# A change to a kernel

A Trainium2 kernel in Tile. Each change is traced through the code before it is run; then its result is given, and at the end why.

## The inputs

From the reference program:

~~~python
D_MODEL = 1024
BATCH = 1
SEQ = 1024
DEPTH = 2
HEAD_DIM = 64
GRID_W = 64
NA_HEADS = 4
SW_HEADS = 6
SW_KV_HEADS = 2
AX_HEADS = 6
AX_KV_HEADS = 2
MIX_WIDTH = (NA_HEADS + SW_HEADS + AX_HEADS) * HEAD_DIM
NA_WIN_ROWS = 8
NA_WIN_COLS = 16
SW_RADIUS = 128
BLOCK = 128
T5_BUCKETS = 32
T5_MAX_DIST = 128
ROPE_THETA = 10000.0
FFN_HIDDEN = ((8 * D_MODEL + 3 * 256 - 1) // (3 * 256)) * 256
IN_SPLITS = (NA_HEADS * HEAD_DIM, NA_HEADS * HEAD_DIM, NA_HEADS * HEAD_DIM,
             SW_HEADS * HEAD_DIM, SW_KV_HEADS * HEAD_DIM, SW_KV_HEADS * HEAD_DIM,
             AX_HEADS * HEAD_DIM, AX_KV_HEADS * HEAD_DIM, AX_KV_HEADS * HEAD_DIM)
IN_WIDTH = sum(IN_SPLITS)
GROUP_WIDTHS = (NA_HEADS * HEAD_DIM, SW_HEADS * HEAD_DIM, AX_HEADS * HEAD_DIM)
EPS = 1e-6
NEG_INF = -1e30
kernel_name = "hybrid_parallel_heads_encoder"
_drawn_inputs = setup_inputs
def setup_inputs(seed: int = 0) -> dict:
    key = jax.random.key(seed)
    ks = jax.random.split(key, 18)
    D = D_MODEL
    L = DEPTH
    F = FFN_HIDDEN
    def nrm(k, shape, scale):
        return jax.random.normal(k, shape, jnp.float32) * scale
    return {
        "x": nrm(ks[0], (BATCH, SEQ, D), 1.0),
        "c": nrm(ks[1], (BATCH, D), 1.0),
        "w_mod": nrm(ks[2], (L, D, 6 * D), 0.5 * D ** -0.5),
        "b_mod": nrm(ks[3], (L, 6 * D), 0.01),
        "g_attn": 1.0 + nrm(ks[4], (L, D), 0.01),
        "w_in": nrm(ks[5], (L, D, IN_WIDTH), D ** -0.5),
        "rpb_na": nrm(ks[6], (L, NA_HEADS, 2 * NA_WIN_ROWS - 1, 2 * NA_WIN_COLS - 1), 0.1),
        "sink_sw": nrm(ks[7], (L, SW_HEADS), 0.5),
        "t5_table": nrm(ks[8], (T5_BUCKETS, SW_HEADS), 0.1),
        "gq_ax": 1.0 + nrm(ks[9], (L, HEAD_DIM), 0.01),
        "gk_ax": 1.0 + nrm(ks[10], (L, HEAD_DIM), 0.01),
        "g_group": 1.0 + nrm(ks[11], (L, MIX_WIDTH), 0.01),
        "w_o": nrm(ks[12], (L, MIX_WIDTH, D), MIX_WIDTH ** -0.5),
        "g_ffn": 1.0 + nrm(ks[13], (L, D), 0.01),
        "w_gu": nrm(ks[14], (L, D, 2 * F), D ** -0.5),
        "w_down": nrm(ks[15], (L, F, D), F ** -0.5),
        "g_final": 1.0 + nrm(ks[16], (D,), 0.01),
    }
def setup_inputs(seed=0):
    import zlib
    import numpy as np
    out = dict(_drawn_inputs(seed))
    spreads = {}
    factors = {'g_attn': 8.0,
     'rpb_na': 6.647,
     'sink_sw': 8.0,
     't5_table': 7.348,
     'gq_ax': 8.0,
     'gk_ax': 8.0,
     'g_group': 8.0,
     'g_ffn': 8.0,
     'g_final': 5.791}
    for name, (base, spread) in spreads.items():
        noise = np.random.default_rng([zlib.crc32(name.encode()), seed]).standard_normal(out[name].shape)
        drawn = base * np.exp(spread * noise) if base else spread * noise
        out[name] = __import__('jax').numpy.asarray(drawn.astype(out[name].dtype))
    for name, factor in factors.items():
        out[name] = (out[name] * factor).astype(out[name].dtype)
    return out
~~~

## The kernel

This version passes the check below. Parts that the changes do not touch are left out, as marked.

~~~python
from contextlib import ExitStack
import numpy as np
import concourse.bass as bass
from concourse import mybir
from concourse._compat import with_exitstack
from concourse.masks import make_identity
F32 = mybir.dt.float32
F32R = mybir.dt.float32r
AF = mybir.ActivationFunctionType
ALU = mybir.AluOpType
AX = mybir.AxisListType
PSUM = bass.MemoryType.PSUM
DRAM = bass.MemoryType.DRAM
P = 128
D = 1024
S = 1024
KC = D // P
H = 512
FF = 2816
NF = FF // P
EPS = 1e-6
# ... lines 22 to 29 stand in the diff
    return ap.to_broadcast(shape)
# ... lines 31 to 37 stand in the diff
            kw["space"] = space
            if space == PSUM:
                kw.pop("side")
        cm = tc.tile_pool(**kw)
        p = cm.__enter__()
        return cm, p
    def close(cm):
        cm.__exit__(None, None, None)
    cp = ctx.enter_context(tc.tile_pool(name="const", bufs=1))
    wp = ctx.enter_context(tc.tile_pool(name="weights", bufs=1))
    dp = ctx.enter_context(tc.tile_pool(name="dram", bufs=1, space=DRAM))
    ident = cp.tile([P, P], F32, name="ident")
# ... lines 50 to 52 left out
    ones = cp.tile([P, 1], F32, name="ones")
    dve.memset(ones, 1.0)
    epst = cp.tile([P, 1], F32, name="epst")
    dve.memset(epst, EPS)
    condT = cp.tile([P, KC], F32, name="condT")
# ... lines 58 to 61 left out
    xd = dp.tile([P, KC, S], F32, name="xd")
    qkd = dp.tile([8, 2, 2, 64, S], F32, name="qkd")
    zAd = dp.tile([4, P, 23, 64], F32, name="zAd")
    skA = [dp.tile([64, 1860], F32, name=f"skA{l}") for l in range(2)]
    skB = dp.tile([6, P, 512], F32, name="skB")
    biasB = dp.tile([6, P, 384], F32, name="biasB")
    def stage():
        return wp.tile([P, 1024], F32, name="wst", tag="wst", bufs=2)
    def parts(t, a):
        return t if a == 1 else t.rearrange("p (a b) -> p a b", a=a)
    def split_tile(st, a=1, hl=None, eng=None):
        pl, tag, bufs = hl or (wp, "whl", 8)
        hi = pl.tile([P, 1024], F32R, name="whi", tag=tag, bufs=bufs)
        lo = pl.tile([P, 1024], F32R, name="wlo", tag=tag, bufs=bufs)
        act.copy(hi, st)
        (eng or pool).tensor_tensor(out=lo, in0=st, in1=f32(hi), op=ALU.subtract)
        return parts(hi, a), parts(lo, a)
    def split_w(src, a=1, hl=None, eng=None):
        st = stage()
        for dst, s in src(parts(st, a)):
            sp.dma_start(dst, s)
        return split_tile(st, a, hl, eng)
    def w_in_src(l, cols, kp):
        def src(v):
            rows = A["w_in"][l, 2 * kp * P : (2 * kp + 2) * P, :]
            rows = rows.rearrange("(k p) n -> p k n", p=P)
            o = 0
            for a, b in cols:
                yield v[:, :, o : o + b - a], rows[:, :, a:b]
                o += b - a
        return src
    C_COLS = [(1408, 1920)]
    V_COLS = [(512, 768), (1280, 1408), (1920, 2048)]
# ... lines 95 to 98 left out
    def w_rows(w, r0, hl=None):
        return split_w(lambda v: [(v, w[r0 : r0 + P, :])], 1, hl)
    def mm3(ps, ah, al, bh, bl, first, last):
        pe.matmul(ps, ah, bh, start=first, stop=False)
        pe.matmul(ps, al, bh, start=False, stop=False)
        pe.matmul(ps, ah, bl, start=False, stop=last)
    def mod_finish(l, g, ps, cols=slice(0, 8)):
# ... lines 106 to 117 left out
    def mod_step(l, g, k, acc, shared):
        st = (
            wp.tile([P, 1024], F32, name="wmt", tag="whl", bufs=8) if shared else stage()
        )
        sp.dma_start(st, A["w_mod"][l, k * P : (k + 1) * P, g * 1024 : (g + 1) * 1024])
        ck = condT[:, k : k + 1]
        if k == 0:
            dve.tensor_scalar(out=acc, in0=st, scalar1=ck, scalar2=None, op0=ALU.mult)
        else:
            dve.scalar_tensor_tensor(
                out=acc, in0=st, scalar=ck, in1=acc, op0=ALU.mult, op1=ALU.add
            )
    def mod_columns(l, g, acc, psp, tag="mm"):
        ps = psp.tile([P, 512], F32, name="ps_mod", tag=tag)
        for n in range(8):
            pe.matmul(
                ps[:, n : n + 1], acc[:, n * P : (n + 1) * P], ones, start=True, stop=True
            )
        mod_finish(l, g, ps[:, 0:8])
    def acc_tile():
        return cp.tile([P, 1024], F32, name="acc", tag="acc")
    todo = [(0, g) for g in (2, 3, 4, 5)] + [(1, g) for g in range(6)]
    going = [0, None]
    def mod_next(psp, shared=False):
        if not todo:
# ... lines 143 to 156 stand in the diff
        for n in range(KC):
            if n == 0:
                act.activation(ssq, xt[:, n, c], AF.Square)
                continue
            sq = ntp.tile([P, H], F32, name="sq", tag="sq", bufs=2)
            act.activation(sq, xt[:, n, c], AF.Square)
            (eng or dve).tensor_tensor(out=ssq, in0=ssq, in1=sq, op=ALU.add)
        return ssq
    def rstd_cols(ssqs, width, nt, sp_, psp, tag="mm"):
        ps = psp.tile([P, 512], F32, name="ps_st", tag=tag)
        for j in range(nt):
            for i, s in enumerate(ssqs):
                pe.matmul(
                    ps[:, j : j + 1],
                    s[:, j * P : (j + 1) * P],
                    ones,
                    start=(i == 0),
                    stop=(i == len(ssqs) - 1),
                )
        r = sp_.tile([P, 8], F32, name="rstd", tag="rstd", bufs=2)
        act.activation(r[:, :nt], ps[:, :nt], AF.Sqrt, bias=epst, scale=1.0 / width)
        dve.reciprocal(r[:, :nt], r[:, :nt])
        return r
    def spread(r, j0, psp, tag="mm"):
        ps = psp.tile([P, 512], F32, name="ps_r", tag=tag)
        for j in range(4):
            pe.transpose(
                ps[:, j * P : (j + 1) * P], bc(r[:, j0 + j : j0 + j + 1], [P, P]), ident
            )
        return ps
    def h_chunk(ntp, rows, xt, half, n, l, o, sh0, hh, hl, on_pool):
        c = slice(half * H, (half + 1) * H)
        t = ntp.tile([P, H], F32, name="nt", tag="nt", bufs=3)
        sh = mods[l][:, sh0 + n : sh0 + n + 1]
        dve.scalar_tensor_tensor(
            out=t, in0=xt[:, n, c], scalar=gsc[l][:, o + n : o + n + 1], in1=rows,
            op0=ALU.mult, op1=ALU.mult,
        )
        act.activation(hh[:, n, c], t, AF.Identity, bias=sh)
        if on_pool:
            pool.tensor_scalar(
                out=t, in0=t, scalar1=1.0, scalar2=sh, op0=ALU.mult, op1=ALU.add
            )
            pool.tensor_tensor(out=hl[:, n, c], in0=t, in1=f32(hh[:, n, c]), op=ALU.subtract)
        else:
            dve.scalar_tensor_tensor(
                out=hl[:, n, c], in0=t, scalar=sh, in1=f32(hh[:, n, c]),
                op0=ALU.add, op1=ALU.subtract,
            )
    def norm_h(ntp, psp, xt, half, l, o, sh0, hh, hl):
        ssq = square_sum(ntp, xt, half)
        rows = spread(rstd_cols([ssq], D, 4, ntp, psp), 0, psp)
        for n in range(KC):
            h_chunk(ntp, rows, xt, half, n, l, o, sh0, hh, hl, n % 2)
    ps_cm, psl = open_pool("ps0", bufs=8, space=PSUM)
    x_cm, xp = open_pool("x", side="left")
    xt = xp.tile([P, KC, S], F32, name="xt")
    h_cm, hp = open_pool("h", side="right")
# ... lines 215 to 293 stand in the diff
            mm3(
# ... lines 295 to 306 stand in the diff
        sp.dma_start(
            skA[l], bc(A["rpb_na"][l].rearrange("h i d -> (h i d)")[None, :], [64, 1860])
        )
    close(st_cm)
    for l in range(2):
        last_layer = l == 1
# ... lines 313 to 341 stand in the diff
            ts_ = slice(t * P, (t + 1) * P)
            ps = psl.tile([P, 512], F32, name="ps_c", tag="mm")
            for k in range(KC):
# ... lines 345 to 361 stand in the diff
                out=q,
                in0=ps.rearrange("p (h d) -> p h d", h=8),
                in1=bc(r8[:, :, None], [P, 8, 64]),
# ... lines 365 to 372 stand in the diff
            q5 = q.rearrange("p h (a b f) -> p h a b f", a=2, b=2)
            t5_ = t2.rearrange("p h (a b f) -> p h a b f", a=2, b=2)
            s4 = cst[:, 1, :].rearrange("p (a b f) -> p a b f", a=2, b=2)
            for b in range(2):
                pool.tensor_tensor(
                    out=t5_[:, :, :, b, :],
                    in0=q5[:, :, :, 1 - b, :],
# ... lines 380 to 398 stand in the diff
            for g in range(2):
                pq = psl.tile([P, 4, P], F32R, name="pq", tag="mm")
                for i in range(4):
# ... lines 402 to 419 stand in the diff
            for k in range(KC):
                wh, wl = wV[k // 2]
                mm3(ps, hh[:, k, ts_], hl[:, k, ts_], wh[:, k % 2], wl[:, k % 2], k == 0, k == 7)
            return ps
        def v_split(t, ps):
            p3 = ps.rearrange("p (h d) -> p h d", h=8)
            act.copy(vs[:, t, :, 0:64], p3)
# ... lines 427 to 438 stand in the diff
            oneh = ct.tile([32, 512], F32R, name="oneh")
# ... lines 440 to 487 stand in the diff
                    z[hf * 64 : hf * 64 + 64],
                    bass.AP(
                        tensor=skA[l].tensor,
                        offset=skA[l].offset + 15 + h * 465 + 31 * (1 - hf),
                        ap=[[1859, 64], [31, 14], [1, 64]],
                    ),
                )
# ... lines 495 to 509 stand in the diff
                    mm3(ps, wh[:, k], wl[:, k], hh[:, k, c], hl[:, k, c], k == 0, k == 7)
                o = ab.tile([P, 2, H], F32, name="qko", tag="qko", bufs=2)
                ob = ab.tile([P, H], F32R, name="qkh", tag="qkh", bufs=2)
                act.activation(o[:, 0, :], ps, AF.Copy, scale=-0.125 if isq else 1.0)
                act.activation(ob, ps, AF.Copy, scale=-0.125 if isq else 1.0)
                dve.tensor_tensor(
                    out=o[:, 1, :], in0=o[:, 0, :], in1=f32(ob), op=ALU.subtract
                )
                if l == 0:
                    mod_next(psl, shared=True)
                for j in range(2):
                    sp.dma_start(
                        qkd[oc, j, :, :, c].rearrange("z p t -> p z t"),
                        o[j * 64 : j * 64 + 64],
                    )
        close(ab_cm)
        close(h_cm)
        close(ps_cm)
        y_cm, yp = open_pool("y", side="right")
        y = yp.tile([P, 8, S], F32, name="y")
        at_cm, atp = open_pool("att", side="right")
        psS_cm, psS = open_pool("psS", bufs=2, space=PSUM)
        psT_cm, psT = open_pool("psT", bufs=PS_T, space=PSUM)
        psV_cm, psV = open_pool("psV", bufs=4 - PS_T, space=PSUM)
        edge = [
            atp.tile([P, 2, 2, 256], F32R, name="edge", tag="edge", bufs=2) for _ in range(2)
# ... lines 536 to 564 left out
        class Pair:
            def __init__(self, row, vh, p):
                self.row, self.vh, self.p = row, vh, p
                self.rs = rs_tile()
# ... lines 569 to 585 left out
            def combine(self):
                r0 = (self.row % 2) * 64
                o0 = 64 - r0
                half = self.p // 2
                t = atp.tile([P, H], F32, name="cmb", tag="cmb", bufs=1)
                act.copy(t[r0 : r0 + 64], self.pvt[o0 : o0 + 64])
                dve.tensor_tensor(
                    out=y[r0 : r0 + 64, self.row // 2, half * H : (half + 1) * H],
                    in0=self.pvt[r0 : r0 + 64],
                    in1=t[r0 : r0 + 64],
                    op=ALU.add,
                )
        open_pv = [None]
# ... lines 599 to 606 stand in the diff
                j = 2 * self.p + c
                s = psS.tile([P, 1024], F32, name="sC", tag="S")
                for kb in range(2):
                    ks = slice(kb * 512, (kb + 1) * 512)
# ... lines 611 to 624 left out
            def turn(self, c):
# ... lines 626 to 628 left out
                for kb in range(2):
                    T = t_tile()
                    for i in range(4):
                        kc = kb * 4 + i
                        pe.transpose(T[:, i, :], self.pr[c][:, kc * P : (kc + 1) * P], ident)
                    split_pt(T, self.pt[kb][0][:, :, cc], self.pt[kb][1][:, :, cc])
            def pv(self, part):
                self.products(
                    [
                        (kb * 4 + i, self.pt[kb][0][:, i, :], self.pt[kb][1][:, i, :])
                        for kb in range(2)
                        for i in range(4)
# ... lines 641 to 661 stand in the diff
            def __init__(self, h, p, head):
                super().__init__(h, h, p)
                self.hd = head
                self.inner = p in (1, 2)
                self.pr = [None, None]
            def qk(self, c):
                rs, z, j = self.rs, self.hd.z, 2 * self.p + c
                s = psS.tile([P, 2, 512], F32, name="sA", tag="S")
                pr = self.pr[c] = pr_tile()
                if self.inner:
                    k0 = P * (j - 2)
                    parts = [(s[:, 0, :288], k0, 288), (s[:, 1, :288], k0 + 288, 288)]
# ... lines 674 to 679 left out
                else:
                    parts = [(s[:, 0, :], 0 if self.p == 0 else 512, 512)]
# ... lines 682 to 695 left out
                act.activation(
                    pw, pw, AF.Exp, bias=rs[:, c : c + 1], scale=-1.0,
                    accum_out=rs[:, 2 + c : 3 + c],
# ... lines 699 to 701 left out
            def turn(self, c):
# ... lines 703 to 712 left out
                if c and self.inner:
# ... lines 714 to 716 left out
                    pe.transpose(T[:, 1, :], self.pr[1][:, 512:640], ident)
# ... lines 718 to 720 left out
            def pv(self, part):
                k0 = {0: 0, 1: 1, 2: 3, 3: 4}[self.p]
                movs = [(k0 + i, self.pt[0][:, i, :], self.pt[1][:, i, :]) for i in range(4)]
                if self.inner:
                    e = self.e
                    movs.append((k0 - 1, e[:, 0, 0, :], e[:, 1, 0, :]))
                    movs.append((k0 + 4, e[:, 0, 1, :], e[:, 1, 1, :]))
# ... lines 728 to 735 stand in the diff
                sp.dma_start(self.z, biasB[h])
        class PairB(Pair):
            def __init__(self, h, p, group, head):
                super().__init__(4 + h, 4 + h // 3, p)
                self.gr, self.hd, self.h = group, head, h
                self.left, self.right = p > 0, p < 3
            def qk(self, c):
                rs, p = self.rs, self.p
                sk = sinkc[:, l * 6 + self.h : l * 6 + self.h + 1]
                if c == 0:
                    self.s = psS.tile([P, 2, 512], F32, name="sB", tag="S")
# ... lines 747 to 764 left out
                act.activation(
                    pr[:, c, a : b + 1], pr[:, c, a : b + 1], AF.Exp, bias=rs[:, c : c + 1],
                    scale=-1.0, accum_out=rs[:, 2 + c : 3 + c],
# ... lines 768 to 807 left out
        def norm_sum(chunks, ss, last):
            n = chunks[last]
            for half in range(2):
# ... lines 811 to 814 left out
                sq = atp.tile([P, H], F32, name="gsq", tag="cmb", bufs=1)
                act.activation(sq, y[:, n, c], AF.Square)
                pool.tensor_tensor(out=ss[:, c], in0=ss[:, c], in1=sq, op=ALU.add)
        def norm_scale(chunks, r):
            for half in range(2):
                c = slice(half * H, (half + 1) * H)
                ps = spread(r, 4 * half, psT, tag="T")
                rb = atp.tile([P, H], F32, name="rb", tag="rb", bufs=2)
# ... lines 823 to 827 left out
        for h in range(6):
            for p in range(4):
                stream.append((lambda h=h, p=p: PairC(h, p), None))
        for h in range(4):
            for p in range(4):
                stream.append((lambda h=h, p=p: PairA(h, p, heads["A", h]), None))
        for h in range(6):
            for p in range(4):
                stream.append(
                    (lambda h=h, p=p: PairB(h, p, heads["G", h // 3], heads["B", h]), None)
                )
# ... lines 839 to 847 stand in the diff
        norms = {
            23: ((5, 6, 7), 384.0), 39: ((0, 1), 256.0), 63: ((2, 3, 4), 384.0),
# ... lines 850 to 888 left out
        ps_cm, psl = open_pool("ps1", bufs=8, space=PSUM)
        x_cm, xp = open_pool("x", side="left")
        xt = xp.tile([P, KC, S], F32, name="xt")
# ... lines 892 to 896 left out
        for half, pl in ((0, y0p), (1, y1p)):
            yhl.append([pl.tile([P, 8, H], F32R, name=f"yhl{half}{i}") for i in range(2)])
        korder = (5, 6, 7, 0, 1, 2, 3, 4)
        for half in range(2):
            c = slice(half * H, (half + 1) * H)
            for k in korder:
                g = vec[:, 64 + k : 65 + k]
                act.activation(yhl[half][0][:, k, :], y[:, k, c], AF.Copy, scale=g)
                dve.scalar_tensor_tensor(
                    out=yhl[half][1][:, k, :], in0=y[:, k, c], scalar=g,
                    in1=f32(yhl[half][0][:, k, :]), op0=ALU.mult, op1=ALU.subtract,
                )
        def residual(ps, n, c, g0):
            dve.scalar_tensor_tensor(
                out=xt[:, n, c], in0=ps, scalar=mod[:, g0 + n : g0 + n + 1], in1=xt[:, n, c],
                op0=ALU.mult, op1=ALU.add,
            )
        pss = [psl.tile([P, 512], F32, name="ps_o", tag="mm") for _ in range(8)]
# ... lines 915 to 921 stand in the diff
                    pss[n], wh[:, ns], wl[:, ns], yhl[0][0][:, k, :], yhl[0][1][:, k, :],
                    ki == 0, ki == 7,
                )
        for n in range(KC):
            residual(pss[n], n, slice(0, H), 16)
        close(y0_cm)
        close(y_cm)
        h_cm, hp = open_pool("h2", side="right")
        hh = hp.tile([P, KC, S], F32R, name="hh2")
        hl = hp.tile([P, KC, S], F32R, name="hl2")
        nt_cm, ntp = open_pool("nt", side="right")
        for n in range(KC):
            wh, wl = w_cols(w_o, n * P)
            ps = psl.tile([P, 512], F32, name="ps_o", tag="mm")
            for ki, k in enumerate(korder):
                mm3(ps, wh[:, k], wl[:, k], yhl[1][0][:, k, :], yhl[1][1][:, k, :], ki == 0, ki == 7)
            residual(ps, n, slice(H, S), 16)
        for half in range(2):
            norm_h(ntp, psl, xt, half, l, 8, 24, hh, hl)
# ... lines 941 to 956 left out
        def gu_block(b):
# ... lines 958 to 967 left out
            order = [(0, 0), (0, 1), (1, 0), (1, 1)]
            if b == 0:
                order = [(0, 0), (1, 0), (0, 1), (1, 1)]
# ... lines 971 to 973 left out
        def down(b, gs, ws, half):
            c = slice(half * H, (half + 1) * H)
            for n in range(KC):
                ns = slice(n * P, (n + 1) * P)
                ps = psl.tile([P, 512], F32, name="ps_d", tag="mm")
                for i in range(2):
                    mm3(
                        ps, ws[i][0][:, ns], ws[i][1][:, ns], gs[i][0][:, c], gs[i][1][:, c],
                        i == 0, i == 1,
                    )
                residual(ps, n, c, 40)
        NB = NF // 2
        prev = None
        for b in range(NB):
            gs = gu_block(b)
            if prev is not None and b < NB - 1:
                ws = []
                for i in range(2):
                    ws.append(w_rows(w_down, (2 * prev[0] + i) * P, (ffp, "wd", 4)))
                    mod_next(psl)
                for half in range(2):
                    down(*prev, ws, half)
            elif prev is not None:
# ... lines 997 to 1003 left out
        for half in range(2):
# ... lines 1005 to 1007 left out
        if not last_layer:
            h_cm, hp = open_pool("h", side="right")
            hh = hp.tile([P, KC, S], F32R, name="hh")
            hl = hp.tile([P, KC, S], F32R, name="hl")
# ... lines 1012 to 1018 left out
    for half in range(2):
        ssq = square_sum(ntp, xt, half)
# ... lines 1021 to 1078 left out
def kernel(**inputs):
# ... lines 1080 to 1083 left out
    arrays, A, C = {}, {}, {}
# ... lines 1085 to 1087 left out
        A[name] = nc.dram_tensor(
            f"in_{name}_dram", a.shape, mybir.dt.from_np(a.dtype), kind="ExternalInput"
        ).ap()
    for name, a in _constants().items():
        arrays[f"const_{name}_dram"] = a
        C[name] = nc.dram_tensor(
# ... lines 1094 to 1100 left out
~~~

## The check

Each version is built for the chip and then run in the instruction-level simulator with its race detector on. The run must end, and the outputs must be finite and agree with the reference within bounds. A version can fail by a data race, a semaphore race, a deadlock, NaN or inf, wrong values, a read of memory that it has not written, or a refusal by the build. The simulator fills memory that was never written with NaN and refuses most reads of bytes that still belong to an earlier tile. Tile gives a tile its slot at its first write; tiles of one tag take their slots in the order in which the code first writes them, while other ready work may be reordered; a deadlock over slots is found when the kernel is built.

## Change 1, to the kernel above

~~~diff
--- before.py
+++ after.py
@@ -22,8 +22,14 @@
 MASKED = 1e30
 BIG = 3.0e38
 PS_T = 3
-class Ctx:
-    pass
+class InOrder:
+    def __init__(self, tc, engine):
+        self.tc, self.engine = tc, engine
+    def __getattr__(self, name):
+        op = getattr(self.engine, name)
+        def issue(*args, **kwargs):
+            return self.tc.keep_in_program_order(op(*args, **kwargs))
+        return issue
 def f32(ap):
     return ap.bitcast(F32)
 def bc(ap, shape):
@@ -31,7 +37,9 @@
 @with_exitstack
 def trunk(ctx: ExitStack, tc, A, C, out, dbg=None):
     nc = tc.nc
-    pe, act, dve, pool, sp = nc.tensor, nc.scalar, nc.vector, nc.gpsimd, nc.sync
+    pe, act, dve, pool, sp = (
+        InOrder(tc, e) for e in (nc.tensor, nc.scalar, nc.vector, nc.gpsimd, nc.sync)
+    )
     def open_pool(name, bufs=1, side="left", space=None):
         kw = dict(name=name, bufs=bufs, side=side, reuse_waits="tile")
         if space is not None:
@@ -143,14 +151,17 @@
             return
         l, g = todo[0]
         k = going[0]
+        if k == KC:
+            if psp is None:
+                return
+            mod_columns(l, g, going[1], psp)
+            todo.pop(0)
+            going[0] = 0
+            return mod_next(psp, shared)
         if k == 0:
             going[1] = cp.tile([P, 1024], F32, name="acc", tag="acc")
         mod_step(l, g, k, going[1], shared)
         going[0] += 1
-        if k == KC - 1:
-            mod_columns(l, g, going[1], psp)
-            todo.pop(0)
-            going[0] = 0
     def square_sum(ntp, xt, half, eng=None):
         ssq = ntp.tile([P, H], F32, name="ssq", tag="ssq", bufs=2)
         c = slice(half * H, (half + 1) * H)
@@ -215,79 +226,112 @@
     hh = hp.tile([P, KC, S], F32R, name="hh")
     hl = hp.tile([P, KC, S], F32R, name="hl")
     st_cm, stp = open_pool("start", side="right")
-    c8 = stp.tile([KC, P], F32, name="c8")
-    sp.dma_start(c8, A["c"][0].rearrange("(k p) -> k p", p=P))
-    act.activation(c8, c8, AF.Silu)
-    pst = psl.tile([P, 512], F32, name="pst", tag="mm")
-    pe.transpose(pst[:, :KC], c8, ident[:KC, :KC])
-    dve.tensor_copy(condT, pst[:, :KC])
-    for l in range(2):
+    s2_cm, stp2 = open_pool("start2", side="left")
+    def x_load(half):
+        xn = []
+        for j in range(4):
+            t = stp.tile([P, D], F32, name="xn", tag="xn", bufs=4)
+            r0 = half * H + j * P
+            sp.dma_start(t, A["x"][0, r0 : r0 + P, :])
+            xn.append(t)
+        return xn
+    def x_rms(half, xn):
+        r = stp2.tile([P, 4], F32, name="rx", tag="rx", bufs=2)
+        for j in range(4):
+            junk = stp.tile([P, D], F32, name="junk", tag="junk", bufs=1)
+            act.activation(junk, xn[j], AF.Square, accum_out=r[:, j : j + 1])
+        act.activation(r, r, AF.Sqrt, bias=epst, scale=1.0 / D)
+        dve.reciprocal(r, r)
+        ps = spread(r, 0, psl)
+        rb = stp2.tile([P, H], F32, name="rb", tag="rb", bufs=2)
+        act.copy(rb, ps)
+        return rb
+    def x_turn(half, xn, ns):
+        c = slice(half * H, (half + 1) * H)
+        for n in ns:
+            ps = psl.tile([P, 512], F32, name="ps_x", tag="mm")
+            for i in range(4):
+                pe.transpose(
+                    ps[:, i * P : (i + 1) * P], xn[i][:, n * P : (n + 1) * P], ident
+                )
+            if n % 2:
+                act.copy(xt[:, n, c], ps)
+            else:
+                dve.tensor_copy(xt[:, n, c], ps)
+    def load_vecs(l):
         v = stp.tile([72, P], F32, name="v72", tag="v72", bufs=2)
-        sp.dma_start(v[0:48], A["b_mod"][l].rearrange("(k p) -> k p", p=P))
-        sp.dma_start(v[48:56], A["g_attn"][l].rearrange("(k p) -> k p", p=P))
-        sp.dma_start(v[56:64], A["g_ffn"][l].rearrange("(k p) -> k p", p=P))
-        sp.dma_start(v[64:72], A["g_group"][l].rearrange("(k p) -> k p", p=P))
+        pool.dma_start(v[0:48], A["b_mod"][l].rearrange("(k p) -> k p", p=P))
+        pool.dma_start(v[48:56], A["g_attn"][l].rearrange("(k p) -> k p", p=P))
+        pool.dma_start(v[56:64], A["g_ffn"][l].rearrange("(k p) -> k p", p=P))
+        pool.dma_start(v[64:72], A["g_group"][l].rearrange("(k p) -> k p", p=P))
+        return v
+    def turn_vecs(l, v):
         pst = psl.tile([P, 512], F32, name="pst", tag="mm")
         pe.transpose(pst[:, :72], v, ident[:72, :72])
         dve.tensor_copy(vecs[l], pst[:, :72])
-    def x_load(half):
-        xn = []
-        for j in range(2):
-            t = stp.tile([P, 2, D], F32, name="xn", tag="xn", bufs=3)
-            r0 = half * H + j * 2 * P
-            sp.dma_start(t, A["x"][0, r0 : r0 + 2 * P, :].rearrange("(i p) d -> p i d", p=P))
-            xn.append(t)
-        return xn
-    def x_turn(half, xn):
-        for n in range(KC):
-            ps = psl.tile([P, 512], F32, name="ps_x", tag="mm")
-            for i in range(4):
-                pe.transpose(
-                    ps[:, i * P : (i + 1) * P], xn[i // 2][:, i % 2, n * P : (n + 1) * P], ident
-                )
-            if n % 2 and half == 0:
-                dve.tensor_copy(xt[:, n, half * H : (half + 1) * H], ps)
-            else:
-                act.copy(xt[:, n, half * H : (half + 1) * H], ps)
-        return square_sum(stp, xt, half, pool if half else dve)
-    def x_rows(ssq):
-        ps = spread(rstd_cols([ssq], D, 4, stp, psl), 0, psl)
-        rb = stp.tile([P, H], F32, name="rb", tag="rb", bufs=2)
-        act.copy(rb, ps)
-        return rb
-    rows = [x_rows(x_turn(0, x_load(0))), None]
-    T0 = 4
-    pssC = [psl.tile([P, 512], F32, name="ps_c", tag="mm") for _ in range(T0)]
-    wC = []
-    for n in range(KC):
-        gm = stp.tile([P, KC, 2, P], F32, name="gm", tag="gm", bufs=2)
+    def gm_load(n):
+        gm = stp.tile([P, KC, 2, P], F32, name="gm", tag="gm", bufs=3)
         for g in range(2):
             c0 = g * 1024 + n * P
             sp.dma_start(
                 gm[:, :, g, :], A["w_mod"][0, :, c0 : c0 + P].rearrange("(k p) n -> p k n", p=P)
             )
-        if n % 2 == 0:
-            wC.append(split_w(w_in_src(0, C_COLS, n // 2), 2))
-        if n == 3:
-            xn1 = x_load(1)
+        return gm
+    def gemv_block(n, gm):
         ga = stp.tile([P, 2 * P], F32, name="ga", tag="ga", bufs=2)
+        gb = stp.tile([P, 3, 2 * P], F32, name="gb", tag="gb", bufs=1)
         for k in range(KC):
             src = gm[:, k, :, :].rearrange("p g n -> p (g n)")
             ck = condT[:, k : k + 1]
             if k == 0:
                 dve.tensor_scalar(out=ga, in0=src, scalar1=ck, scalar2=None, op0=ALU.mult)
-            else:
+            elif k < 5:
                 dve.scalar_tensor_tensor(
                     out=ga, in0=src, scalar=ck, in1=ga, op0=ALU.mult, op1=ALU.add
                 )
+            else:
+                act.activation(gb[:, k - 5, :], src, AF.Copy, scale=ck)
+                if k > 5:
+                    pool.tensor_tensor(
+                        out=gb[:, 0, :], in0=gb[:, 0, :], in1=gb[:, k - 5, :], op=ALU.add
+                    )
         ps = psl.tile([P, 512], F32, name="ps_mod", tag="mm")
         for g in range(2):
-            pe.matmul(
-                ps[:, g : g + 1], ga[:, g * P : (g + 1) * P], ones, start=True, stop=True
-            )
+            for i, t in enumerate((ga, gb[:, 0, :])):
+                pe.matmul(
+                    ps[:, g : g + 1], t[:, g * P : (g + 1) * P], ones,
+                    start=(i == 0), stop=(i == 1),
+                )
         for g in range(2):
             mod_finish(0, g, ps[:, g : g + 1], slice(n, n + 1))
-        h_chunk(stp, rows[0], xt, 0, n, 0, 0, 0, hh, hl, True)
+    c8 = stp.tile([KC, P], F32, name="c8")
+    sp.dma_start(c8, A["c"][0].rearrange("(k p) -> k p", p=P))
+    xn0 = x_load(0)
+    v0 = load_vecs(0)
+    act.activation(c8, c8, AF.Silu)
+    gms = {0: gm_load(0)}
+    wC = [split_w(w_in_src(0, C_COLS, 0), 2)]
+    gms[1] = gm_load(1)
+    pst = psl.tile([P, 512], F32, name="pst", tag="mm")
+    pe.transpose(pst[:, :KC], c8, ident[:KC, :KC])
+    dve.tensor_copy(condT, pst[:, :KC])
+    x_turn(0, xn0, range(KC))
+    rows = [x_rms(0, xn0), None]
+    turn_vecs(0, v0)
+    gms[2] = gm_load(2)
+    gemv_block(0, gms.pop(0))
+    T0 = 4
+    pssC = [psl.tile([P, 512], F32, name="ps_c", tag="mm") for _ in range(T0)]
+    for n in range(KC):
+        if n % 2 == 0 and n < 6:
+            wC.append(split_w(w_in_src(0, C_COLS, n // 2 + 1), 2))
+        if n + 3 < KC:
+            gms[n + 3] = gm_load(n + 3)
+        if n == 4:
+            xn1 = x_load(1)
+        if n + 1 < KC:
+            gemv_block(n + 1, gms.pop(n + 1))
+        h_chunk(stp2, rows[0], xt, 0, n, 0, 0, 0, hh, hl, n % 2)
         wh, wl = wC[n // 2]
         for t in range(T0):
             ts_ = slice(t * P, (t + 1) * P)
@@ -295,12 +339,19 @@
                 pssC[t], hh[:, n, ts_], hl[:, n, ts_], wh[:, n % 2], wl[:, n % 2],
                 n == 0, n == KC - 1,
             )
+        if n == 4:
+            v1 = load_vecs(1)
         if n == 5:
-            ssq1 = x_turn(1, xn1)
-        if n == 7:
-            rows[1] = x_rows(ssq1)
+            x_turn(1, xn1, range(0, 4))
+        if n == 6:
+            x_turn(1, xn1, range(4, KC))
+            turn_vecs(1, v1)
+            rows[1] = x_rms(1, xn1)
     for n in range(KC):
-        h_chunk(stp, rows[1], xt, 1, n, 0, 0, 0, hh, hl, n % 2)
+        sp.dma_start(xd[:, n, 0:H], xt[:, n, 0:H])
+    for n in range(KC):
+        h_chunk(stp2, rows[1], xt, 1, n, 0, 0, 0, hh, hl, n % 2)
+    close(s2_cm)
     sp.dma_start(sinkc, bc(A["sink_sw"].rearrange("l h -> (l h)")[None, :], [P, 12]))
     dve.tensor_scalar(out=sinkc, in0=sinkc, scalar1=-1.0, scalar2=None, op0=ALU.mult)
     for l in range(2):
@@ -313,29 +364,24 @@
         w_in, w_o, w_gu, w_down = A["w_in"][l], A["w_o"][l], A["w_gu"][l], A["w_down"][l]
         mod, vec = mods[l], vecs[l]
         for n in range(KC):
-            sp.dma_start(xd[:, n, :], xt[:, n, :])
+            if l:
+                sp.dma_start(xd[:, n, :], xt[:, n, :])
+            else:
+                sp.dma_start(xd[:, n, H:S], xt[:, n, H:S])
         close(x_cm)
         qk_cm, qkp = open_pool("qk", side="left")
         ct_cm, ct = open_pool("ct", side="left")
         def qk_tile():
-            return qkp.tile([P, S], F32R, name="qk", tag="qk", bufs=10)
-        qkC = [[qk_tile() for _ in range(5)] for _ in range(2)]
+            return qkp.tile([P, 5, S], F32R, name="qk", tag="qk", bufs=2)
+        qkC = [qk_tile() for _ in range(2)]
+        sx = [ct.tile([P, 1024], F32, name="sx", tag="sx", bufs=4) for _ in range(4)]
         g8 = ct.tile([P, 8, 64], F32, name="g8")
         sp.dma_start(g8[:, 0:6, :], bc(A["gq_ax"][l][None, None, :], [P, 6, 64]))
         sp.dma_start(g8[:, 6:8, :], bc(A["gk_ax"][l][None, None, :], [P, 2, 64]))
-        pool.tensor_scalar(
-            out=g8[:, 0:6, :], in0=g8[:, 0:6, :], scalar1=0.125, scalar2=1.0,
-            op0=ALU.mult, op1=ALU.mult,
-        )
+        act.activation(g8[:, 0:6, :], g8[:, 0:6, :], AF.Copy, scale=0.125)
         if l:
             pssC = []
             wC = [split_w(w_in_src(l, C_COLS, kp), 2) for kp in range(4)]
-        sx = []
-        for kp in range(4):
-            st = ct.tile([P, 1024], F32, name="sx", tag="sx", bufs=4)
-            for dst, v in w_in_src(l, V_COLS, kp)(parts(st, 2)):
-                sp.dma_start(dst, v)
-            sx.append(st)
         def c_proj(t):
             if t < len(pssC):
                 return pssC[t]
@@ -345,17 +391,18 @@
                 wh, wl = wC[k // 2]
                 mm3(ps, hh[:, k, ts_], hl[:, k, ts_], wh[:, k % 2], wl[:, k % 2], k == 0, k == 7)
             return ps
-        def c_rope(t, ps):
+        def c_norm(t, ps):
             ts_ = slice(t * P, (t + 1) * P)
             cst = ct.tile([P, 2, 64], F32, name="cst", tag="cst", bufs=2)
             sp.dma_start(cst, C["rope"][ts_])
-            sq = ct.tile([P, 512], F32, name="csq", tag="t1", bufs=6)
+            sq = ct.tile([P, 512], F32, name="csq", tag="t1", bufs=5)
             act.activation(sq, ps, AF.Square)
             r8 = ct.tile([P, 8], F32, name="r8", tag="r8", bufs=2)
             dve.tensor_reduce(
                 out=r8, in_=sq.rearrange("p (h d) -> p h d", h=8), axis=AX.X, op=ALU.add
             )
             act.activation(r8, r8, AF.Sqrt, bias=epst, scale=1.0 / 64)
+            yield
             dve.reciprocal(r8, r8)
             q = ct.tile([P, 8, 64], F32, name="cq", tag="cq", bufs=2)
             dve.tensor_tensor(
@@ -365,8 +412,8 @@
                 op=ALU.mult,
             )
             dve.tensor_tensor(out=q, in0=q, in1=g8, op=ALU.mult)
-            t1 = ct.tile([P, 8, 64], F32, name="ct1", tag="t1", bufs=6)
-            t2 = ct.tile([P, 8, 64], F32, name="ct2", tag="t1", bufs=6)
+            t1 = ct.tile([P, 8, 64], F32, name="ct1", tag="t1", bufs=5)
+            t2 = ct.tile([P, 8, 64], F32, name="ct2", tag="t1", bufs=5)
             pool.tensor_tensor(
                 out=t1, in0=q, in1=bc(cst[:, 0:1, :], [P, 8, 64]), op=ALU.mult
             )
@@ -380,19 +427,19 @@
                     in1=bc(s4[:, None, :, b, :], [P, 8, 2, 16]),
                     op=ALU.mult,
                 )
-            dve.tensor_tensor(out=t1, in0=t1, in1=t2, op=ALU.add)
+            yield t1, t2
+        def c_split(t1):
             qn = ct.tile([P, 2, 5, 2, 64], F32R, name="qn", tag="qn", bufs=3)
-            for g in range(2):
-                tq = t1[:, 3 * g : 3 * g + 3, :]
-                tk = bc(t1[:, 6 + g : 7 + g, :], [P, 2, 64])
-                act.copy(qn[:, g, 0:3, 0, :], tq)
-                dve.tensor_tensor(
-                    out=qn[:, g, 0:3, 1, :], in0=tq, in1=f32(qn[:, g, 0:3, 0, :]), op=ALU.subtract
-                )
-                act.copy(qn[:, g, 3, :, :], tk)
-                dve.tensor_tensor(
-                    out=qn[:, g, 4, :, :], in0=tk, in1=f32(qn[:, g, 3, :, :]), op=ALU.subtract
-                )
+            tq = t1[:, 0:6, :].rearrange("p (g h) d -> p g h d", g=2)
+            tk = bc(t1[:, 6:8, None, :], [P, 2, 2, 64])
+            act.copy(qn[:, :, 0:3, 0, :], tq)
+            act.copy(qn[:, :, 3, :, :], tk)
+            dve.tensor_tensor(
+                out=qn[:, :, 0:3, 1, :], in0=tq, in1=f32(qn[:, :, 0:3, 0, :]), op=ALU.subtract
+            )
+            dve.tensor_tensor(
+                out=qn[:, :, 4, :, :], in0=tk, in1=f32(qn[:, :, 3, :, :]), op=ALU.subtract
+            )
             return qn
         def c_turn(t, qn):
             ts_ = slice(t * P, (t + 1) * P)
@@ -402,18 +449,17 @@
                     pe.transpose(
                         pq[:, i, :], qn[:, g, i, :, :].rearrange("p a d -> p (a d)"), identr
                     )
-                for i in range(4):
-                    if i % 2:
-                        act.copy(qkC[g][i][:, ts_], f32(pq[:, i, :]))
-                    else:
-                        dve.tensor_copy(qkC[g][i][:, ts_], f32(pq[:, i, :]))
+                if g:
+                    act.copy(qkC[g][:, 0:4, ts_], f32(pq))
+                else:
+                    dve.tensor_copy(qkC[g][:, 0:4, ts_], f32(pq))
             pk = psl.tile([P, 2, P], F32R, name="pk", tag="mm")
             for g in range(2):
                 pe.transpose(
                     pk[:, g, :], qn[:, g, 4, :, :].rearrange("p a d -> p (a d)"), identr
                 )
-            act.copy(qkC[0][4][:, ts_], f32(pk[:, 0, :]))
-            dve.tensor_copy(qkC[1][4][:, ts_], f32(pk[:, 1, :]))
+            act.copy(qkC[0][:, 4, ts_], f32(pk[:, 0, :]))
+            dve.tensor_copy(qkC[1][:, 4, ts_], f32(pk[:, 1, :]))
         def v_proj(t):
             ts_ = slice(t * P, (t + 1) * P)
             ps = psl.tile([P, 512], F32, name="ps_v", tag="mm")
@@ -427,12 +473,9 @@
             dve.tensor_tensor(
                 out=vs[:, t, :, 64:128], in0=p3, in1=f32(vs[:, t, :, 0:64]), op=ALU.subtract
             )
-        qns = {}
-        for t in range(8):
-            ps = c_proj(t)
-            if t > 1:
-                c_turn(t - 2, qns.pop(t - 2))
-            qns[t] = c_rope(t, ps)
+        for kp in range(4):
+            for dst, v in w_in_src(l, V_COLS, kp)(parts(sx[kp], 2)):
+                sp.dma_start(dst, v)
         if l == 0:
             t5 = ct.tile([32, 6], F32, name="t5")
             sp.dma_start(t5, A["t5_table"])
@@ -440,48 +483,71 @@
             pool.dma_start(oneh, C["onehot"])
             mB = ct.tile([P, 384], F32, name="mB")
             sp.dma_start(mB, C["maskB"])
-            for h in range(6):
-                t5b = ct.tile([32, P], F32, name="t5b", tag="t5b", bufs=2)
-                t5h = ct.tile([32, 2, P], F32R, name="t5h", tag="t5h", bufs=2)
-                pool.tensor_copy(t5b, bc(t5[:, h : h + 1], [32, P]))
-                pool.tensor_copy(t5h[:, 0, :], t5b)
-                pool.tensor_tensor(
-                    out=t5h[:, 1, :], in0=t5b, in1=f32(t5h[:, 0, :]), op=ALU.subtract
-                )
-                ps = psl.tile([P, 512], F32, name="ps_b", tag="mm")
-                for i in range(2):
-                    pe.matmul(ps, t5h[:, i, :], oneh, start=(i == 0), stop=(i == 1))
-                u = ct.tile([P, 512], F32, name="u", tag="t1", bufs=6)
-                act.copy(u, ps)
-                sp.dma_start(skB[h], u)
-                b = ct.tile([P, 384], F32, name="bB", tag="t1", bufs=6)
-                sp.dma_start(
-                    b,
-                    bass.AP(
-                        tensor=skB.tensor, offset=skB[h].offset + 127, ap=[[511, P], [1, 384]]
-                    ),
-                )
-                pool.tensor_tensor(out=b, in0=mB, in1=b, op=ALU.subtract)
-                sp.dma_start(biasB[h], b)
-        wV = [split_tile(sx[kp], 2, eng=(dve if kp % 2 else pool)) for kp in range(4)]
+            t5h = ct.tile([32, 2, 6], F32R, name="t5h")
+            dve.tensor_copy(t5h[:, 0, :], t5)
+            dve.tensor_tensor(out=t5h[:, 1, :], in0=t5, in1=f32(t5h[:, 0, :]), op=ALU.subtract)
+        def bias_row(h):
+            ps = psl.tile([P, 512], F32, name="ps_b", tag="mm")
+            for i in range(2):
+                pe.matmul(
+                    ps, bc(t5h[:, i, h : h + 1], [32, P]), oneh, start=(i == 0), stop=(i == 1)
+                )
+            u = ct.tile([P, 512], F32, name="u", tag="bB", bufs=2)
+            act.copy(u, ps)
+            sp.dma_start(skB[h], u)
+        def bias_table(h):
+            b = ct.tile([P, 384], F32, name="bB", tag="bB", bufs=2)
+            sp.dma_start(
+                b,
+                bass.AP(
+                    tensor=skB.tensor, offset=skB[h].offset + 127, ap=[[511, P], [1, 384]]
+                ),
+            )
+            pool.tensor_tensor(out=b, in0=mB, in1=b, op=ALU.subtract)
+            sp.dma_start(biasB[h], b)
+        def split_wV():
+            return [split_tile(sx[kp], 2, eng=(dve if kp % 2 else pool)) for kp in range(4)]
+        ahead = 6 if l == 0 else 0
+        psc = {t: c_proj(t) for t in range(ahead)}
+        qts, qns = {}, {}
+        early = []
+        for t in range(9):
+            if t + ahead < 8:
+                psc[t + ahead] = c_proj(t + ahead)
+            if t < 8:
+                norm = c_norm(t, psc.pop(t))
+                next(norm)
+            if l == 0 and 3 <= t <= 6:
+                early.append(v_proj(t - 3))
+            if t < 8:
+                qts[t] = next(norm)
+            if t > 0:
+                t1, t2 = qts.pop(t - 1)
+                dve.tensor_tensor(out=t1, in0=t1, in1=t2, op=ALU.add)
+                qns[t - 1] = c_split(t1)
+            if t > 1:
+                c_turn(t - 2, qns.pop(t - 2))
+            if t + ahead == 7:
+                wV = split_wV()
+            if l == 0:
+                if 1 <= t <= 6:
+                    bias_row(t - 1)
+                if 2 <= t <= 7:
+                    bias_table(t - 2)
+        while len(early) < 2:
+            early.append(v_proj(len(early)))
+        c_turn(7, qns.pop(7))
+        if l == 0:
+            early.append(v_proj(4))
+        close(ct_cm)
+        vs_cm, vsp = open_pool("vs", side="left")
+        vs = vsp.tile([P, 8, 8, P], F32R, name="vs")
         for t in range(8):
-            if t < 2:
-                c_turn(6 + t, qns.pop(6 + t))
-            if t == 2:
-                close(ct_cm)
-                vs_cm, vsp = open_pool("vs", side="left")
-                vs = vsp.tile([P, 8, 8, P], F32R, name="vs")
-                for i, ps in enumerate(early):
-                    v_split(i, ps)
-            ps = v_proj(t)
-            if t < 2:
-                early = [ps] if t == 0 else early + [ps]
-            else:
-                v_split(t, ps)
+            v_split(t, early[t] if t < len(early) else v_proj(t))
         ab_cm, ab = open_pool("ab", side="left")
         mA = ab.tile([P, 64], F32, name="mA")
         sp.dma_start(mA, C["maskA"])
-        for h in range(4):
+        def z_load(h):
             z = ab.tile([P, 14, 64], F32, name="zt", tag="zt", bufs=2)
             for hf in range(2):
                 sp.dma_start(
@@ -495,15 +561,25 @@
             pool.tensor_tensor(
                 out=z, in0=bc(mA[:, None, :], [P, 14, 64]), in1=z, op=ALU.subtract
             )
+            return z
+        def z_store(h, z):
             sp.dma_start(zAd[h, :, 0:14, :], z)
             pool.memset(z[64:128, 2, :], MASKED)
             pool.memset(z[0:64, 10, :], MASKED)
+            return z
+        def z_inner(h, z):
             sp.dma_start(zAd[h, :, 14:23, :], z[:, 2:11, :])
         for oc in range(8):
             c0 = oc * P if oc < 4 else 768 + (oc - 4) * P
             isq = oc in (0, 1, 4, 5, 6)
             wh, wl = w_cols(w_in, c0)
+            if oc < 4:
+                z = z_load(oc)
+            if 1 <= oc < 5:
+                z_inner(oc - 1, zp)
             for half in range(2):
+                if oc < 4 and half:
+                    zp = z_store(oc, z)
                 c = slice(half * H, (half + 1) * H)
                 ps = psl.tile([P, 512], F32, name="ps_ab", tag="mm")
                 for k in range(KC):
@@ -599,8 +675,9 @@
         class PairC(Pair):
             def __init__(self, h, p):
                 super().__init__(10 + h, 6 + h // 3, p)
-                self.q = qkC[h // 3][h % 3]
-                self.k = qkC[h // 3][3:]
+                g = qkC[h // 3]
+                self.q = g[:, h % 3, :]
+                self.k = [g[:, 3, :], g[:, 4, :]]
                 self.pr = [None, None]
             def qk(self, c):
                 rs = self.rs
@@ -641,21 +718,18 @@
                     ],
                     part,
                 )
-        def load_q(oc, j):
-            dst = qk_tile()
+        def load_q(dst, oc, j):
             pool.dma_start(dst, qkd[oc, j].rearrange("z p t -> (z p) t"))
             return dst
-        def load_k(oc, j):
-            res = []
+        def load_k(t, oc, j):
             for z in range(2):
-                dst = qk_tile()
-                pool.dma_start(dst, bc(qkd[oc, j, z : z + 1], [2, 64, S]))
-                res.append(dst)
-            return res
+                pool.dma_start(t[:, z, :], bc(qkd[oc, j, z : z + 1], [2, 64, S]))
+            return [t[:, 0, :], t[:, 1, :]]
         class HeadA:
             def __init__(self, h):
-                self.k = load_k(2 + h // 2, h % 2)
-                self.q = load_q(h // 2, h % 2)
+                t = qk_tile()
+                self.k = load_k(t, 2 + h // 2, h % 2)
+                self.q = load_q(t[:, 2, :], h // 2, h % 2)
                 self.z = atp.tile([P, 23, 64], F32, name="zA", tag="zA", bufs=2)
                 sp.dma_start(self.z, zAd[h])
         class PairA(Pair):
@@ -728,8 +802,12 @@
                 self.products(movs, part)
         class GroupB:
             def __init__(self, g):
-                self.k = load_k(7, g)
-                self.q = [load_q(4 + h // 2, h % 2) for h in range(3 * g, 3 * g + 3)]
+                t = qk_tile()
+                self.k = load_k(t, 7, g)
+                self.q = [
+                    load_q(t[:, 2 + h % 3, :], 4 + h // 2, h % 2)
+                    for h in range(3 * g, 3 * g + 3)
+                ]
         class HeadB:
             def __init__(self, h):
                 self.z = atp.tile([P, 384], F32, name="bz", tag="bz", bufs=2)
@@ -839,9 +917,9 @@
         preload = {}
         def at(n, key, make):
             preload.setdefault(n, []).append((key, make))
-        for n, h in ((14, 0), (18, 1), (25, 2), (29, 3)):
+        for n, h in ((14, 0), (25, 1), (29, 2), (33, 3)):
             at(n, ("A", h), lambda h=h: HeadA(h))
-        for n, g in ((36, 0), (42, 1)):
+        for n, g in ((37, 0), (41, 1)):
             at(n, ("G", g), lambda g=g: GroupB(g))
         for h in range(6):
             at(40 + 4 * h - 4, ("B", h), lambda h=h: HeadB(h))
@@ -915,7 +993,7 @@
         for ki, k in enumerate(korder):
             wh, wl = w_rows(w_o, k * P)
             if l == 0:
-                mod_next(psl, shared=True)
+                mod_next(None, shared=True)
             for n in range(KC):
                 ns = slice(n * P, (n + 1) * P)
                 mm3(
~~~

### Trace

1. The hunks, in order.
 - `InOrder` wraps the five engines, so each engine's instructions keep program order.
 - `mod_next` moves `mod_columns` from the call with `k == KC - 1` to the following call, and returns when `psp is None`.
 - Start: new pool `start2`; `xn` (4 slots), `gm` (3), `gb`; the sums come from `accum_out`; `xd` is stored in halves.
 - `qk` becomes `[P, 5, S]` with 2 slots; `t1` has 5 slots; `c_rope` becomes the generator `c_norm` plus `c_split`.
 - The bias work is interleaved through `bB` (2 slots), and up to five `v_proj` banks are kept in `early`.
 - The `zt` work moves into the `oc` loop.
 - Heads load into slices of one `qk` tile at new preload points.
 - The output projection calls `mod_next(None, shared=True)`.

2. Start-up slots. `gms` holds blocks 0, 1 and 2. Block 0 is consumed by `gemv_block(0, ...)` before `gm_load(3)` in trip n = 0. In trip n = 4 the load is block 7 and blocks 5, 6 and 7 are live, so three slots suffice. `xn` fills four slots; both `x_turn(0, ...)` and `x_rms(0, ...)` precede `x_load(1)` at n = 4. `whl` holds four pairs for `wC`, which is exactly 8. `turn_vecs(0, v0)` precedes `gemv_block(0, ...)`. Partial sums `ga` and `gb[:, 0, :]` join in PSUM with start on i = 0 and stop on i = 1, so k = 0 to 7 is covered.

3. PSUM in the layer 0 C section: can program order stall on eight banks? `ahead = 6` holds banks for t = 0 to 5, and t = 0 adds the seventh. After the norm, 1 to 6 remain; t = 1 adds 7 and frees 1. At t = 2, five remain while `c_turn(0)` rotates three. At t = 3, `v_proj(0)` comes before `next(norm)` finishes, giving 3 to 7 plus one, six. At t = 6, two C banks and four early ones make six, falling to five before the bias row and turn. No trip needs more than eight live banks.

4. Tag `t1`: trip t holds `csq`, `ct1` and `ct2`, plus the previous trip's `t1` and `t2`: five of five. The previous pair is released by the add and `c_split` before the next trip. `split_wV` runs at t = 1 in layer 0, after `c_proj(7)`, the last reader of `wC`; the eight `whl` slots are then free to turn over.

5. Heads on two `qk` slots. PairC 0 to 11 use `qkC[0]`; `HeadA(0)` comes at 14. PairC 12 to 23 use `qkC[1]`; `HeadA(1)` comes at 25. A0 covers 24 to 27 and `HeadA(2)` comes at 29; A1 ends at 31 with `HeadA(3)` at 33; A2 ends at 35 with group 0 at 37; A3 ends at 39 with group 1 at 41. The printed PairC `q` and `k` are consumed in `qk`. The stream loop's own lines are left out, so its lookahead cannot be checked.

6. The modulation bookkeeping. Does every column group get written before use now that the columns come one call late? `todo` starts with (0,2), (0,3), (0,4), (0,5). In the `oc` loop, layer 0 calls `mod_next(psl, shared=True)` 8 × 2 = 16 times. Calls 1 to 8 do the steps k = 0 to 7 of (0,2), leaving `going[0] = 8`. Call 9 meets `k == KC`, runs `mod_columns` for (0,2), pops it, and recurses into step 0 of (0,3). Calls 10 to 16 do steps 1 to 7. After call 16 `todo[0]` is (0,3), `going[0]` is 8, and its columns have not been written.

7. Could the attention stream call it in between? `mod_next` always passes `mod_columns` the default tag `mm`. Open there are `psS` (2 × 2 banks), `psT` (3) and `psV` (1): all eight banks, with no room for an `mm` tile. The old count also closes without such calls: 16 + 8 is exactly three groups, (0,2), (0,3) and (0,4).

8. Output projection, layer 0: `mod_next(None, shared=True)` runs for ki = 0 to 7. At ki = 0, `k == KC` and `psp is None`, so it returns and changes nothing. A middle call and the last do the same. So no step of (0,4) runs here; the author's aim of avoiding a ninth `mm` bank beside the eight `pss` stops all progress. The old version made eight steps and the columns of (0,4) here.

9. What reads them next? `residual(..., 16)` reads columns 16 to 23, group 2, written by call 9. The second-half loop over n has no `mod_next`. Then `norm_h(ntp, psl, xt, half, l, 8, 24, hh, hl)` makes `h_chunk` read `gsc[l][:, o + n ...]` at columns 8 to 15 and `mods[l][:, sh0 + n ...]` at 24 to 31. Columns 24 to 31 are group 3, whose `mod_finish` has not been issued. The second norm's scale comes from group 4, whose accumulation has not begun; the body of `mod_finish` is left out, but group 3 alone suffices. The printed `mod_next(psl)` calls come later, in the `NB` loop, so Tile sees a read followed by a later write and makes no wait for that value.

10. Is an initial value possible? The allocation of `mods` and `gsc` is among left-out lines; nothing printed fills them beforehand. Their layer 0 contents by then are groups 0, 1 and 2 only. Any preset would still give the wrong modulation.

11. Remaining place: in `z_store`, `zp` is assigned at oc = 0, half = 1, before `z_inner(0, zp)` at oc = 1. Two `zt` slots cover z and zp, since `z_load(oc)` follows the previous `z_inner`. This is sound.

12. Weighing: no certain stall of the build was found, though the new program order leaves some risk there. The missing (0,3) and (0,4) columns are certain on every schedule. The first fault met is expected to be layer 0's second norm reading modulation columns that were never written; the NaN fill would then spread from that read.

Verdict before the run: it reads memory that it has not written, or goes out of bounds (chance of passing: 5 in 100).

### Result

The version read memory that it had not written, or went out of bounds.

~~~text
RuntimeError: Attempt to read data for sbuf tensor gsc0_79 (id: 15) accessed memory that's uninitialized
~~~

## Trying a fix

Steps 6 to 9 found this: `gsc0_79` is layer 0's scale tile, `gsc[l]` in `h_chunk`, whose columns 8 to 15 need group 4; the calls with `None` stalled on pending group 3. The repair must write pending columns while banks are free and before their readers.

~~~diff
--- before.py
+++ after.py
@@ -147,4 +147,9 @@
     todo = [(0, g) for g in (2, 3, 4, 5)] + [(1, g) for g in range(6)]
     going = [0, None]
+    def mod_flush(psp):
+        if going[0] == KC:
+            l, g = todo.pop(0)
+            mod_columns(l, g, going[1], psp)
+            going[0] = 0
     def mod_next(psp, shared=False):
         if not todo:
@@ -599,4 +604,5 @@
                         o[j * 64 : j * 64 + 64],
                     )
+        mod_flush(psl)
         close(ab_cm)
         close(h_cm)
@@ -1015,4 +1021,5 @@
                 mm3(ps, wh[:, k], wl[:, k], yhl[1][0][:, k, :], yhl[1][1][:, k, :], ki == 0, ki == 7)
             residual(ps, n, slice(H, S), 16)
+        mod_flush(psl)
         for half in range(2):
             norm_h(ntp, psl, xt, half, l, 8, 24, hh, hl)
@@ -1070,4 +1077,5 @@
                     ws.append(w_rows(w_down, (2 * prev[0] + i) * P, (ffp, "wd", 4)))
                     mod_next(psl)
+                mod_flush(psl)
                 for half in range(2):
                     down(*prev, ws, half)
@@ -1084,4 +1092,5 @@
                 down(*t, ws, half)
         close(ff_cm)
+        mod_flush(psl)
         if not last_layer:
             h_cm, hp = open_pool("h", side="right")
~~~

Group 3 is written before the attention, so the eight calls with `None` step group 4, and the flush before `norm_h` writes it with the eight `pss` tiles already read. The last two flushes cover group 5 and layer 1 should a pending group meet its reader. Each needs one `mm` bank, where none is held for long. The left-out `mod_next` calls and layer 1, not yet seen to pass, leave some risk; a pass is expected. Chance of passing: 85 in 100.

The patched version passed the check.

The patched version was not run on a chip. The patch cures the fault: by the count of the printed calls, the first and second added calls of `mod_flush` supply groups 3 and 4. Only at the flushes does it give up the one-call delay. The last two calls were not tested alone, and may find nothing pending. That `gsc[l]` columns 8 to 15 "need group 4" rests on the unprinted `mod_finish`, so it is likely, not shown.

## Why change 1 failed

The rule, from the check and the code: a tile's bytes must be written before they are read, and Tile orders a read only after writes issued before it. In the original kernel `mod_columns` ran inside the eighth step, so a finished accumulation never stayed pending before its reader. On a chip (not run) the same read would likewise come before any write of those columns, so the modulation would be wrong.

The trace in hindsight. The forecast was right, and by the real cause. Steps 6 and 8 decided it, and the recount agrees; the patched version bears it out.

One statement is false. Step 12: "the NaN fill would then spread from that read"; the simulator refused the read itself, so nothing spread.

The message names the read of `gsc`, for which step 9 named group 4. Steps 9 and 10 rested on the unprinted `mod_finish` and allocations; step 7 inferred that the attention stream has no calls. The result settles that the bytes of `gsc0` that were read had no preset. It also settles step 12's doubt about a stall of the build under the new program order: a deadlock over slots is found when the kernel is built, and this version was built and ran as far as this read.

To carry over. When the finishing act of a counted loop is deferred to the next call, count calls up to each reader, and check that a call forbidden to finish does not hold back steps that a reader needs by then.
